# A change to a kernel

A Trainium2 kernel in raw Bass. Each change is traced through the code before it is run; then its result is given, and at the end why.

## The inputs

From the reference program:

~~~python
D_MODEL = 2048
BATCH = 1
SEQ = 256
DEPTH = 1
N_MIXERS = 3
EPS = 1e-6
SB_HEADS = 16
SB_HEAD_DIM = D_MODEL // SB_HEADS
SB_WIDTH = SB_HEADS * SB_HEAD_DIM
Q_BLOCK = 128
GM_CHUNK = 128
GM_GROUPS = 16
GM_WIDTH = D_MODEL
GM_GROUP_DIM = GM_WIDTH // GM_GROUPS
SSD_INNER = 2 * D_MODEL
SSD_HEAD_DIM = 64
SSD_HEADS = SSD_INNER // SSD_HEAD_DIM
SSD_GROUPS = 8
SSD_HPG = SSD_HEADS // SSD_GROUPS
SSD_STATE = 128
SSD_CONV = 4
SSD_CHUNK = 128
SSD_CONV_DIM = SSD_INNER + 2 * SSD_GROUPS * SSD_STATE
SSD_PROJ = SSD_INNER + SSD_CONV_DIM + SSD_HEADS
MLP_HIDDEN = 4 * D_MODEL
N_A = len(range(0, DEPTH, N_MIXERS))
N_B = len(range(1, DEPTH, N_MIXERS))
N_C = len(range(2, DEPTH, N_MIXERS))
DEPTH_2 = 2
MIX = D_MODEL
D_MLA = MIX // 2
D_CONV = MIX - D_MLA
N_HEADS = 8
NOPE_DIM = 128
ROPE_DIM = 64
V_DIM = D_MLA // N_HEADS
QK_DIM = NOPE_DIM + ROPE_DIM
Q_LORA = 512
KV_LORA = 256
ROPE_THETA = 10000.0
CONV_K = 31
_drawn_inputs = setup_inputs
def setup_inputs(seed=0):
    out = dict(first_inputs(seed))
    for name, value in second_inputs(seed + 1).items():
        if name != "x":
            out[name + "_2"] = value
    return out
def setup_inputs(seed=0):
    import zlib
    import numpy as np
    out = dict(_drawn_inputs(seed))
    spreads = {}
    factors = {'norm_mix_g': 3.837,
     'norm_mlp_g': 3.291,
     'sb_q_norm_g': 8.0,
     'sb_k_norm_g': 8.0,
     'ada_b_2': 4.893,
     'norm_g_2': 3.779,
     'q_lat_g_2': 8.0,
     'kv_lat_g_2': 8.0,
     'q_norm_g_2': 8.0,
     'k_norm_g_2': 8.0,
     'glu_b_2': 8.0,
     'dw_b_2': 8.0,
     'conv_ln_g_2': 5.456,
     'conv_ln_b_2': 8.0,
     'b_pw_2': 8.0}
    for name, (base, spread) in spreads.items():
        noise = np.random.default_rng([zlib.crc32(name.encode()), seed]).standard_normal(out[name].shape)
        drawn = base * np.exp(spread * noise) if base else spread * noise
        out[name] = __import__('jax').numpy.asarray(drawn.astype(out[name].dtype))
    for name, factor in factors.items():
        out[name] = (out[name] * factor).astype(out[name].dtype)
    return out
~~~

## The kernel

This version passes the check below. Parts that the changes do not touch are left out, as marked.

~~~python
import numpy as np
import concourse.bass as bass
from concourse import mybir
from contextlib import ExitStack
F32 = mybir.dt.float32
F32R = mybir.dt.float32r
I32 = mybir.dt.int32
ALU = mybir.AluOpType
ACT = mybir.ActivationFunctionType
AXX = mybir.AxisListType.X
K = 1024
EPS = 1e-6
D = 2048
CONVP = 0
class Engine:
    def __init__(self, sem):
        self.sem, self.n, self.seen, self.ops = sem, 0, {}, []
    def wait(self, *tokens):
        for t in tokens:
            if isinstance(t, list):
                self.wait(*t)
            elif t is not None and self.seen.get(t[0], 0) < t[1]:
                self.seen[t[0]] = t[1]
                self.ops.append(lambda e, s=t[0], v=t[1]: e.wait_ge(s, v))
    def do(self, fn, *after, inc=True):
        self.wait(*after)
        if inc:
            self.n += 1
            self.ops.append(lambda e: fn(e).then_inc(self.sem, 1))
            return (self.sem, self.n)
        self.ops.append(fn)
        return None
    def last(self):
        return (self.sem, self.n) if self.n else None
class Slots:
    def __init__(self, n):
        self.n, self.i, self.rel = n, 0, [[] for _ in range(n)]
    def take(self):
        s = self.i % self.n
        self.i += 1
        assert self.rel[s] is not None, "slot still held"
        w, self.rel[s] = self.rel[s], None
        return s, w
    def release(self, s, *tokens):
        self.rel[s] = list(tokens)
def build(nc, A, out):
    ctx = ExitStack()
    with ctx:
        sem = lambda n: ctx.enter_context(nc.semaphore(n))
        PE, SC, VE, PO, SP = (Engine(sem("s_" + n)) for n in ("pe", "act", "dve", "pool", "sp"))
        base = 16512
        at = [base]
        def put(name, shape, dt=F32, off=None):
            size = int(np.prod(shape[1:])) * 4
            if off is None:
# ... lines 56 to 62 stand in the diff
        X = put("X", [128, 2, D])
        oA = at[0]
        AH = put("AH", [128, 16, 256], F32R)
        AL = put("AL", [128, 16, 256], F32R)
        oBH = at[0]
        BH = put("BH", [128, 16, 256], F32R)
# ... lines 69 to 76 stand in the diff
        CS = put("CS", [128, 2, 2, 32])
# ... lines 78 to 84 stand in the diff
        assert oS + 9152 + 44 * K <= 229344, (229344 - oS) / K
        IDN = CST[:, 0:128]
        MS = CST[:, 128:256]
        UN = CST[:, 256:384]
        NG = CST[:, 384:512]
        NM = CST[:, 512:640]
        ONE = CST[:, 640:768]
        INVF = CST[:, 768:800]
        MH = CST[:, 800:801]
        N = put("N", [128, 2, D], off=oS)
        QK = put("QK", [128, 2, 2, 512], off=oS)
        SQ = put("SQ", [128, 1024], off=oS + 8 * K)
        V1 = put("V1", [128, 2, 512], off=oS + 12 * K)
        QT1 = put("QT1", [128, 2, 4, 256], off=oS + 16 * K)
        TL = put("TL", [128, 4, 384], off=oS + 24 * K)
        TA = put("TA", [128, 4, 384], off=oS + 30 * K)
        TN = put("TN", [128, 4, 384], off=oS + 36 * K)
        ACC2 = put("ADA", [128, 2, 1024], off=oS + 44 * K)
        RN = put("RN", [128, 2, 2, 512], off=oS + 16 * K)
        VR = put("VR", [128, 3, 128], off=oS + 24 * K)
        DR = put("DR", [31, 2, 1024], off=oS + 26 * K)
        PI = put("PI", [128, 2], I32, off=oS + 34 * K)
        AG = put("AG", [128, 8, 64], off=oS + 35 * K)
        UT = put("UT", [128, 8, 286], off=oS)
        LNS = put("LNS", [128, 4, 256], off=oS)
        o2 = oS + 9152
        SMG = put("SMG", [128, 2, 1024], off=o2)
        SCG = put("SCG", [128, 2, 1024], off=o2 + 8 * K)
        KLH = put("KLH", [128, 2, 256], F32R, off=o2 + 16 * K)
        KLL = put("KLL", [128, 2, 256], F32R, off=o2 + 18 * K)
        KV = put("KV", [128, 2, 512], off=o2 + 20 * K)
        QN = put("QN", [128, 2, 384], off=o2 + 24 * K)
        QR = put("QR", [128, 4, 64], off=o2 + 27 * K)
        KR2 = put("KR2", [128, 4, 64], off=o2 + 28 * K)
        TT = put("TTr", [128, 4, 512], off=o2 + 29 * K)
        SCO = put("SCO", [128, 2, 384], off=o2 + 37 * K)
# ... lines 121 to 124 left out
        ULL = put("ULL", [128, 8, 256], F32R, off=oA + 8 * K)
# ... lines 126 to 129 left out
        UG = put("UG", [128, 2, 512], off=oBH + 4 * K)
        CA = put("CA", [128, 8, 256], off=oBH + 8 * K)
        NQ = put("NQ", [128, 2, 512], off=oBL)
        NK = put("NK", [128, 2, 256], off=oBL + 4 * K)
        QLH = put("QLH", [128, 4, 256], F32R, off=oBL + 8 * K)
        QLL = put("QLL", [128, 4, 256], F32R, off=oBL + 12 * K)
# ... lines 136 to 149 stand in the diff
            return VE.do(lambda e: e.tensor_copy(o, i), *w)
        def act(o, i, f, *w, **k):
            return SC.do(lambda e: e.activation(o, i, f, **k), *w)
        def tt(E, o, a, b, op, *w):
            return E.do(lambda e: e.tensor_tensor(o, a, b, op), *w)
        def ts(E, o, a, s1, s2, op0, op1, *w):
            if s2 is None:
                return E.do(lambda e: e.tensor_scalar(o, a, s1, None, op0), *w)
            return E.do(lambda e: e.tensor_scalar(o, a, s1, s2, op0, op1), *w)
        def stt(o, a, s, b, op0, op1, *w):
            return VE.do(lambda e: e.scalar_tensor_tensor(out=o, in0=a, scalar=s, in1=b, op0=op0, op1=op1), *w)
        def red(o, a, op, *w):
            return VE.do(lambda e: e.tensor_reduce(o, a, AXX, op), *w)
        def mm(o, l, r, st, sp, *w, inc=False, **k):
            return PE.do(lambda e: e.matmul(o, l, r, start=st, stop=sp, **k), *w, inc=inc)
        def tr(o, i, ident, *w, inc=False):
            return PE.do(lambda e: e.transpose(o, i, ident), *w, inc=inc)
        def power(o, ms, n, *w):
            return tt(PO, o, ms, MH.to_broadcast([128, n]), ALU.pow, *w)
# ... lines 169 to 173 left out
        def flip(src, kts, wsrc, done, H, L, evac, *w):
            b, pb, wb = bank()
            for i, kt in enumerate(kts):
                for t in range(2):
                    last = tr(pb[:, (2 * i + t) * 128:(2 * i + t + 1) * 128], src(kt, t), IDN, wb, wsrc, c_tok,
                              inc=(i == 1 and t == 1))
            fs, wf = f_slots.take()
            f = FB[:, fs, :]
            te = evac(f, pb, kts, [last, wf])
            t_slots.release(b, te)
            tl = split(f, fs, te, H, L, *w)
# ... lines 185 to 195 stand in the diff
                return te
            return go
        def plain(f, pb, kts, w):
# ... lines 199 to 270 stand in the diff
                self.end, self.last_unit, self.pair = None, None, {}
        plan = []
        def unit(g, c, src, r0, k0, nk, c0, w, st, sp):
            plan.append(dict(g=g, c=c, src=src, r0=r0, k0=k0, nk=nk, c0=c0, w=w, st=st, sp=sp))
        jobs = []
        def spawn(gen):
            jobs.append(gen)
# ... lines 278 to 283 left out
        raw_sem = [sem(f"s_raw{i}") for i in range(NR)]
# ... lines 285 to 287 left out
        def issue_dma():
# ... lines 289 to 294 left out
            SP.wait(raw_free.get(i - NR))
            if kind == "w":
                dst = RAW[:, s, 0:u["nk"] * u["w"]].rearrange("p (k n) -> p k n", k=u["nk"])
                src = u["src"][u["r0"]:u["r0"] + 128 * u["nk"], u["c0"]:u["c0"] + u["w"]].rearrange("(k p) n -> p k n", p=128)
            else:
                l, pc, kt = u
                dst = RAW[:, s, :]
                src = A["ada_w_2"][l, kt * 128:(kt + 1) * 128, pc * 1024:(pc + 1) * 1024]
            SP.ops.append(lambda e: e.dma_start(dst, src).then_inc(raw_sem[s], 16))
        ada_slots = Slots(2)
        ada = dict(tok=None, slot=0, w=None)
        mod_tok = {}
        def ada_reduce(l, pc, slot, tok):
            b, pb, wb = bank()
            for j in range(8):
# ... lines 310 to 316 stand in the diff
        def take_item():
            i = state["item"]
            state["item"] += 1
            kind, u = items[i]
            s = i % NR
            there = (raw_sem[s], 16 * (i // NR + 1))
            if kind == "a":
                l, pc, kt = u
                if kt == 0:
                    ada["slot"], ada["w"] = ada_slots.take()
# ... lines 327 to 333 stand in the diff
                raw_free[i] = t
                if kt == 15:
                    spawn(ada_reduce(l, pc, ada["slot"], t))
            else:
                n = u["nk"] * u["w"]
                h, wh = hl_slots.take()
                r, H, L = RAW[:, s, 0:n], WH[:, h, 0:n], WL[:, h, 0:n]
                th = copy_act(H, r, there, wh)
                tl = tt(VE, L, r, H.bitcast(F32), ALU.subtract, there, th)
# ... lines 343 to 346 left out
        def run():
# ... lines 348 to 352 left out
            for i, u in enumerate(plan):
# ... lines 354 to 359 left out
                if u["st"]:
# ... lines 361 to 364 left out
                    PE.wait(wp)
# ... lines 366 to 373 left out
                PE.wait(th, tl)
                for k in range(u["nk"]):
                    kt = u["k0"] + k
                    PE.wait(g.tok[kt])
                    wh, wl = WH[:, h, k * W:(k + 1) * W], WL[:, h, k * W:(k + 1) * W]
                    for t in range(2):
                        o = P[:, 2 * p + t, 0:W]
                        xh, xl = g.H[:, kt, t * 128:(t + 1) * 128], g.L[:, kt, t * 128:(t + 1) * 128]
                        end = k == u["nk"] - 1
# ... lines 383 to 385 left out
                hl_slots.release(h, last)
                g.end = last
                if u["sp"]:
                    spawn(g.done(u["c"], p, last))
                pump()
                if g.fence and i + 1 < len(plan) and u is g.last_unit:
# ... lines 392 to 417 stand in the diff
        def qkv_done(c, p, tok):
# ... lines 419 to 425 stand in the diff
                spawn(sb_heads(j, 1))
# ... lines 427 to 433 stand in the diff
            o = 8 + 24 * kind
            q = red(ST[:, o:o + 8], SQ[:, :].rearrange("p (a d) -> p a d", d=128), ALU.add, q)
            q = ts(VE, ST[:, o + 8:o + 16], ST[:, o:o + 8], 1.0 / 128, EPS, ALU.mult, ALU.add, q)
            yield
            q = power(ST[:, o + 16:o + 24], ST[:, o + 8:o + 16], 8, q)
            q = tt(PO, n8, n8, ST[:, o + 16:o + 24].rearrange("p (a b) -> p a b", b=1).to_broadcast([128, 8, 128]), ALU.mult, q)
            yield
            sc = GQ[:, 0:1] if kind == 0 else col["sb_k_norm_g"]
            for hp in range(2):
                b, pb, wb = bank()
                for h in range(2):
# ... lines 445 to 451 stand in the diff
            qkt["T"][kind] = te
        tl_rel = [None, None]
        def sb_heads(j, hp):
            while None in qkt["T"]:
                yield
            sl, t1s, nls = [], [], []
            for i in range(2):
                h, s = 2 * hp + i, 2 * hp + i
                b, pb, wb = bank()
# ... lines 461 to 499 left out
            fs, wf = f_slots.take()
            te = copy_act(FB[:, fs, :], pb, last, wf)
            t_slots.release(b, te)
            kt = 4 * j + 2 * hp
            tl = split(FB[:, fs, :], fs, te, BH[:, kt:kt + 2, :].rearrange("p a b -> p (a b)"), BL[:, kt:kt + 2, :].rearrange("p a b -> p (a b)"))
            g_wo.tok[kt] = g_wo.tok[kt + 1] = tl
# ... lines 506 to 526 stand in the diff
            for i in (0, 2):
                k = 4 * cc + i
                last, tl = flip(lambda kt, t: RN[:, s, t, (kt - 4 * cc) * 128:(kt - 4 * cc + 1) * 128], (k, k + 1), te, m2[e].tok,
                                m2[e].H[:, k:k + 2, :].rearrange("p a b -> p (a b)"), m2[e].L[:, k:k + 2, :].rearrange("p a b -> p (a b)"),
                                squared, free)
                if i == 2:
                    rn_slots.release(s, last)
                yield
        g_m1.done = m1_done
        def layer(l):
            gz = Gemm(AH, AL, None)
            gq = Gemm(QLH, QLL, None)
            gk = Gemm(KLH, KLL, None)
            gp = Gemm(ULH, ULL, None)
            go = Gemm(BH, BL, None)
# ... lines 542 to 554 stand in the diff
                pp = [P[:, 2 * p, :], P[:, 2 * p + 1, :]]
                if c in (0, 2):
                    for t in range(2):
                        te = copy_act(UV[:, t, :], pp[t], tok, T.get("uvr"))
                    pairs.release(p, te)
                    T["uv"] = te
                    return
                if c in (1, 3):
# ... lines 563 to 568 left out
                    for i in range(4):
                        ct = 4 * j + i
                        b, pb, wb = bank()
# ... lines 572 to 574 left out
                        fs, wf = f_slots.take()
                        ta = act(FB[:, fs, 0:256], pb[:, 256:512], ACT.Sigmoid, last, wf, bias=bg[:, 8 + ct:9 + ct])
                        tb = stt(UT[:, ct, 30:286], pb[:, 0:256], bg[:, ct:ct + 1], FB[:, fs, 0:256], ALU.add, ALU.mult, ta, T["pad"])
                        f_slots.release(fs, tb)
                        t_slots.release(b, tb)
                        conv[ct] = tb
# ... lines 581 to 587 stand in the diff
                        te = copy_act(NQ[:, t, :], pp[t], tok)
                    pairs.release(p, te)
                    yield from latent(NQ, 512, te, 6, gq, QLH, QLL, cgl("q_lat_g_2", 4))
                    return
                if c == 5:
                    for t in range(2):
# ... lines 594 to 622 left out
            def latent(NAT, n, te, o, g, H, L, gain):
                for t in range(2):
                    fs, wf = f_slots.take()
                    q = act(FB[:, fs, 0:n], NAT[:, t, :], ACT.Square, te, wf, accum_out=ST[:, o + t:o + t + 1])
                    f_slots.release(fs, q)
                q = ts(VE, ST[:, o + 2:o + 4], ST[:, o:o + 2], 1.0 / n, EPS, ALU.mult, ALU.add, q)
                q = power(ST[:, o + 4:o + 6], ST[:, o + 2:o + 4], 2, q)
                yield
                for t in range(2):
                    q2 = ts(VE, NAT[:, t, :], NAT[:, t, :], ST[:, o + 4 + t:o + 5 + t], None, ALU.mult, None, q)
# ... lines 633 to 655 stand in the diff
                    last = mm(pb[:, 0:256], ONE, CA[:, ct, :], ct == 0, ct == 7, wb, T["conv"], inc=(ct == 7))
                mu = LNS[:, 0, :]
                t = ts(VE, mu, pb[:, 0:256], 1.0 / 1024, None, ALU.mult, None, last)
                t_slots.release(b, t)
                t = tt(VE, CA[:, :, :], CA[:, :, :], LNS[:, 0:1, :].to_broadcast([128, 8, 256]), ALU.subtract, t)
                yield
                b, pb, wb = bank()
                for cp in range(4):
# ... lines 664 to 675 stand in the diff
                    fs, wf = f_slots.take()
                    for i in range(2):
# ... lines 678 to 684 stand in the diff
            def q_done(g, p, tok):
                while att.get("busyq"):
                    yield
                att["busyq"] = True
                for t in range(2):
                    te = copy_act(QN[:, t, :], P[:, 2 * p + t, 0:384], tok, att.get("rq"))
                pairs.release(p, te)
                for t in range(2):
                    fs, wf = f_slots.take()
# ... lines 694 to 705 left out
            def kv_done(g, p, tok):
# ... lines 707 to 794 left out
                fs, wf = f_slots.take()
                f = FB[:, fs, :]
                for t in range(2):
                    for h in range(2):
                        s = slice((2 * t + h) * 128, (2 * t + h + 1) * 128)
                        te = stt(f[:, s], pb[:, s], ST[:, 52 + 2 * h + t:53 + 2 * h + t], SMG[:, t, (2 * g + h) * 128:(2 * g + h + 1) * 128],
                                 ALU.mult, ALU.mult, last, wf, ri, T["g", 6 + g // 2])
                t_slots.release(b, te)
                yield
                flast, tl = flip(lambda kt, t: f[:, (2 * t + kt - 2 * g) * 128:(2 * t + kt - 2 * g + 1) * 128], (2 * g, 2 * g + 1), te, go.tok,
                                 BH[:, 2 * g:2 * g + 2, :].rearrange("p a b -> p (a b)"), BL[:, 2 * g:2 * g + 2, :].rearrange("p a b -> p (a b)"),
                                 plain)
# ... lines 807 to 813 stand in the diff
                yield from layernorm()
                for j in range(4):
                    b, pb, wb = bank()
                    for i in range(4):
                        gc = MOD[:, l, 32 + 4 * j + i:33 + 4 * j + i].to_broadcast([128, 128])
                        last = mm(pb[:, i * 128:(i + 1) * 128], gc, IDN, True, True, wb, inc=(i == 3))
# ... lines 820 to 822 left out
            def p_done(c, p, tok):
# ... lines 824 to 827 left out
                for i in (0, 2):
                    k = 8 + 4 * c + i
                    T["mp"], _ = flip(lambda kt, t: MP[:, t, (kt - 8 - 4 * c) * 128:(kt - 7 - 4 * c) * 128], (k, k + 1), te, go.tok,
                                      BH[:, k:k + 2, :].rearrange("p a b -> p (a b)"), BL[:, k:k + 2, :].rearrange("p a b -> p (a b)"), plain)
                    if i == 0:
                        yield
            def o_done(c, p, tok):
                for t in range(2):
# ... lines 836 to 844 stand in the diff
                    SP.ops.append(lambda e: e.dma_start(out[0].rearrange("(t p) d -> p t d", p=128)[:, :, c * 512:(c + 1) * 512],
                                                        X[:, :, c * 512:(c + 1) * 512]).then_inc(s_out, 16))
                return
                yield
            def bias(o, c):
# ... lines 850 to 880 left out
            o_units(1, (8, 10, 12, 14))
            o_units(0, (0, 2, 4, 6))
            o_units(1, (0, 2, 4, 6))
            for c in (2, 3):
                o_units(c, (8, 10, 12, 14, 0, 2, 4, 6))
# ... lines 886 to 891 stand in the diff
        for j in range(4):
            for kind in range(3):
                for k in range(0, 16, 2):
                    unit(g_qkv, 3 * j + kind, wq, k * 128, k, 2, kind * 2048 + 512 * j, 512, k == 0, k == 14)
        for cs in ((0, 1), (2, 3)):
            for lo, hi in ((0, 12), (12, 16)):
# ... lines 898 to 905 stand in the diff
                    unit(g_m1, 2 * e + c, A["mlp_w_in"][0], k * 128, k, 2, (2 * e + c) * 512, 512, k == 0, k == 14)
        def m2_units(e):
            for c in range(4):
                for k in range(0, 8, 2):
                    unit(m2[e], c, A["mlp_w_out"][0], e * 1024 + k * 128, k, 2, 512 * c, 512, k == 0, k == 6)
        m1_units(0)
        for e in range(1, 8):
            m1_units(e)
            m2_units(e - 1)
        m2_units(7)
        first_end = len(plan)
# ... lines 917 to 935 stand in the diff
        @block.sync
        def _(e):
            for f in SP.ops:
                f(e)
        @block.scalar
        def _(e):
# ... lines 942 to 944 left out
        def _(e):
# ... lines 946 to 986 left out
~~~

## The check

Each version is built for the chip and then run in the instruction-level simulator with its race detector on. The run must end, and the outputs must be finite and agree with the reference within bounds. A version can fail by a data race, a semaphore race, a deadlock, NaN or inf, wrong values, a read of memory that it has not written, or a refusal by the build. The simulator fills memory that was never written with NaN and refuses most reads of bytes that still belong to an earlier tile.

## Change 1, to the kernel above

~~~diff
--- before.py
+++ after.py
@@ -56,7 +56,7 @@
                 off = at[0]
                 at[0] += (size + 31) // 32 * 32
             return nc.alloc_sbuf_tensor_at(name, shape, dt, offset=off)
-        NR, NH, LA = 6, 4, 3
+        NR, NH, LA = 5, 4, 3
         RAW = put("RAW", [128, NR, 1024])
         WH = put("WH", [128, NH, 1024], F32R)
         WL = put("WL", [128, NH, 1024], F32R)
@@ -69,8 +69,9 @@
         oBL = at[0]
         BL = put("BL", [128, 16, 256], F32R)
         FB = put("FB", [128, 4, 512])
+        PB = put("PB", [128, 4, 256])
         CST = put("CST", [128, 6 * 128 + 32 + 1])
-        VC = put("VC", [128, 3 * 128])
+        VC = put("VC", [128, 276])
         DW = put("DW", [128, 2, 8, 31])
         MOD = put("MOD", [128, 2, 48])
         TRG = put("TRG", [128, 4, 64])
@@ -78,7 +79,7 @@
         TQ = put("TQ", [128, 4, 2, 32])
         TK = put("TK", [128, 4, 2, 32])
         CC = put("CC", [128, 16])
-        ST = put("ST", [128, 64])
+        ST = put("ST", [128, 96])
         SCL = put("SCL", [128, 16])
         GQ = put("GQ", [128, 4])
         oS = at[0]
@@ -136,14 +137,11 @@
         P = ctx.enter_context(nc.psum_tensor("P", [128, 8, 512], F32))
         f_slots = Slots(4)
         t_slots = Slots(4)
+        p_slots = Slots(4)
         pairs = Slots(2)
         def bank():
             s, w = t_slots.take()
             return s, P[:, 4 + s, :], w
-        def fence():
-            marks = [e.last() for e in (PE, SC, VE, PO)]
-            for e in (PE, SC, VE, PO):
-                e.wait(*marks)
         def copy_act(o, i, *w):
             return SC.do(lambda e: e.activation(o, i, ACT.Copy), *w)
         def copy_dve(o, i, *w):
@@ -185,11 +183,15 @@
             for kt in kts:
                 done[kt] = tl
             return last, tl
-        def affine(s, b):
+        def affine(s, b, E):
             def go(f, pb, kts, w):
                 for i, kt in enumerate(kts):
                     o, q = f[:, i * 256:(i + 1) * 256], pb[:, i * 256:(i + 1) * 256]
-                    if b is None:
+                    if E is SC and b is None:
+                        te = act(o, q, ACT.Copy, w, scale=s[:, kt:kt + 1])
+                    elif E is SC:
+                        te = act(o, q, ACT.Identity, w, scale=s[:, kt:kt + 1], bias=b[:, kt:kt + 1])
+                    elif b is None:
                         te = ts(VE, o, q, s[:, kt:kt + 1], None, ALU.mult, None, w)
                     else:
                         te = ts(VE, o, q, s[:, kt:kt + 1], b[:, kt:kt + 1], ALU.mult, ALU.add, w)
@@ -199,72 +201,91 @@
             return copy_act(f, pb, w)
         def squared(f, pb, kts, w):
             return act(f, pb, ACT.Square, w)
-        s_c, s_x, s_v, s_br = sem("s_c"), sem("s_x"), sem("s_v"), sem("s_br")
-        c_tok, x_tok = (s_c, 16), (s_x, 16)
-        SP.ops.append(lambda e: e.dma_start(CST[:, :], A["consts"]).then_inc(s_c, 16))
-        SP.ops.append(lambda e: e.dma_start(X[:, :, :], A["x"][0].rearrange("(t p) d -> p t d", p=128)).then_inc(s_x, 16))
-        rows = [[("norm_mix_g", 16), ("norm_mlp_g", 16), ("norm_g_2", 32), ("q_lat_g_2", 8), ("kv_lat_g_2", 4),
+        s_c, s_v, s_g, s_br = sem("s_c"), sem("s_v"), sem("s_g"), sem("s_br")
+        s_x = [sem(f"s_x{c}") for c in range(4)]
+        c_tok = (s_c, 16)
+        x_in = A["x"][0].rearrange("(t p) d -> p t d", p=128)
+        def load_x(c):
+            SP.ops.append(lambda e: e.dma_start(X[:, :, c * 512:(c + 1) * 512], x_in[:, :, c * 512:(c + 1) * 512]).then_inc(s_x[c], 16))
+        SC.ops.append(lambda e: e.dma_start(VR[0:16, 0, :], A["norm_mix_g"].rearrange("a (r p) -> (a r) p", p=128)).then_inc(s_g, 16))
+        SC.ops.append(lambda e: e.dma_start(CST[:, :], A["consts"]).then_inc(s_c, 16))
+        for c in range(4):
+            load_x(c)
+        rows = [[("norm_mlp_g", 16), ("norm_g_2", 32), ("q_lat_g_2", 8), ("kv_lat_g_2", 4),
                  ("conv_ln_g_2", 16), ("conv_ln_b_2", 16), ("sb_q_norm_g", 1), ("sb_k_norm_g", 1),
                  ("q_norm_g_2", 2), ("k_norm_g_2", 2)],
                 [("dw_b_2", 16), ("glu_b_2", 32), ("c_2", 16)], [("ada_b_2", 96)]]
-        col, nrow, nv = {}, [0, 0, 0], 0
-        def vload(dst, src, **k):
-            SC.ops.append(lambda e: e.dma_start(dst, src, **k).then_inc(s_v, 16))
+        col, nrow, vload, at_col = {"norm_mix_g": VC[:, 0:16]}, [16, 0, 0], [], [0, 114, 178]
         for g, names in enumerate(rows):
             for name, n in names:
                 r = nrow[g]
                 src = A[name][:, 0:128] if name in ("q_norm_g_2", "k_norm_g_2") else A[name].rearrange("a (r p) -> (a r) p", p=128)
-                vload(VR[r:r + n, g, :], src)
-                nv += 1
-                col[name] = VC[:, g * 128 + r:g * 128 + r + n]
+                vload.append((VR[r:r + n, g, :], src, {}))
+                col[name] = VC[:, at_col[g] + r:at_col[g] + r + n]
                 nrow[g] = r + n
-        vload(DR[:, :, :], A["dw_w_2"].rearrange("l k c -> k l c"))
-        vload(PI[:, :], A["positions_2"].rearrange("a (t p) -> p (a t)", p=128), allow_slow_non_contiguous=True)
+        assert nrow == [114, 64, 96]
+        vload.append((DR[:, :, :], A["dw_w_2"].rearrange("l k c -> k l c"), {}))
+        vload.append((PI[:, :], A["positions_2"].rearrange("a (t p) -> p (a t)", p=128), {"allow_slow_non_contiguous": True}))
         for l in range(2):
-            vload(TRG[:, 2 * l, :], A["q_norm_g_2"][l:l + 1, 128:192].to_broadcast([128, 64]))
-            vload(TRG[:, 2 * l + 1, :], A["k_norm_g_2"][l:l + 1, 128:192].to_broadcast([128, 64]))
-        nv += 6
-        v_tok = (s_v, 16 * nv)
+            vload.append((TRG[:, 2 * l, :], A["q_norm_g_2"][l:l + 1, 128:192].to_broadcast([128, 64]), {}))
+            vload.append((TRG[:, 2 * l + 1, :], A["k_norm_g_2"][l:l + 1, 128:192].to_broadcast([128, 64]), {}))
+        v_tok = (s_v, 16 * len(vload))
         b, pb, wb = bank()
-        for g in range(3):
-            n = nrow[g]
-            last = tr(pb[:, g * 128:g * 128 + n], VR[0:n, g, :], CST[0:n, 0:n], v_tok, c_tok, inc=(g == 2))
-        for g in range(3):
-            vc_tok = copy_dve(VC[:, g * 128:g * 128 + nrow[g]], pb[:, g * 128:g * 128 + nrow[g]], last)
-        t_slots.release(b, vc_tok)
-        b, pb, wb = bank()
-        for l in range(2):
-            for c in range(8):
-                o = (l * 8 + c) * 31
-                last = tr(pb[:, o:o + 31], DR[0:31, l, c * 128:(c + 1) * 128], CST[0:31, 0:31], v_tok, inc=(l == 1 and c == 7))
-        dw_tok = copy_dve(DW[:, :, :, :].rearrange("p a b c -> p (a b c)"), pb[:, 0:496], last)
-        t_slots.release(b, dw_tok)
-        gq_tok = ts(VE, GQ[:, 0:1], col["sb_q_norm_g"], 128.0 ** -0.5, None, ALU.mult, None, vc_tok)
-        gq_tok = tt(VE, GQ[:, 1:3], col["q_norm_g_2"], col["k_norm_g_2"], ALU.mult, vc_tok)
-        cc_tok = act(CC[:, :], col["c_2"], ACT.Silu, vc_tok)
-        posf, ang, kk = AG[:, 0, 0:2], AG[:, 1, :], AG[:, 2, :]
-        t0 = copy_dve(posf, PI[:, :], v_tok)
-        for t in range(2):
-            t1 = ts(VE, ang[:, 32 * t:32 * t + 32], INVF, posf[:, t:t + 1], None, ALU.mult, None, t0, c_tok)
-        t1 = ts(VE, kk, ang, float(np.float32(1 / (2 * np.pi))), None, ALU.mult, None, t1)
-        t1 = ts(VE, kk, kk, 12582912.0, None, ALU.add, None, t1)
-        t1 = ts(VE, kk, kk, -12582912.0, None, ALU.add, None, t1)
-        r1, cur = 2 * np.pi, ang
-        for i in range(3):
-            part = np.float32(r1)
-            if i < 2:
-                part = np.uint32(part.view(np.uint32) & np.uint32(0xFFFF8000)).view(np.float32)
-            r1 -= float(part)
-            t1 = stt(AG[:, 3 + i, :], kk, -float(part), cur, ALU.mult, ALU.add, t1)
-            cur = AG[:, 3 + i, :]
-        t1 = ts(VE, cur, cur, float(np.float32(3.1415925)), float(np.float32(-3.1415925)), ALU.min, ALU.max, t1)
-        sv = CS[:, 1, :, :].rearrange("p t f -> p (t f)")
-        cv = CS[:, 0, :, :].rearrange("p t f -> p (t f)")
-        ta = act(sv, cur, ACT.Sin, t1)
-        t2 = ts(VE, AG[:, 6, :], cur, -1.0, None, ALU.mult, None, t1)
-        t2 = tt(VE, AG[:, 7, :], cur, AG[:, 6, :], ALU.max, t2)
-        t2 = ts(VE, AG[:, 6, :], AG[:, 7, :], -1.0, float(np.float32(np.pi / 2)), ALU.mult, ALU.add, t2)
-        cs_tok = act(cv, AG[:, 6, :], ACT.Sin, t2)
+        last = tr(pb[:, 0:16], VR[0:16, 0, :], CST[0:16, 0:16], (s_g, 16), c_tok, inc=True)
+        mg_tok = copy_dve(VC[:, 0:16], pb[:, 0:16], last)
+        t_slots.release(b, mg_tok)
+        C = {}
+        def load_vectors():
+            for dst, src, k in vload:
+                SC.ops.append(lambda e, dst=dst, src=src, k=k: e.dma_start(dst, src, **k).then_inc(s_v, 16))
+            SC.ops.append(lambda e: e.preload_act_table_set("silu_and_others"))
+            yield
+            yield
+            yield
+            yield
+            b, pb, wb = bank()
+            for g in range(3):
+                n = nrow[g]
+                last = tr(pb[:, g * 128:g * 128 + n], VR[0:n, g, :], CST[0:n, 0:n], v_tok, c_tok, wb, inc=(g == 2))
+            copy_dve(VC[:, 16:114], pb[:, 16:114], last)
+            copy_dve(VC[:, 114:178], pb[:, 128:192], last)
+            C["vc"] = vc_tok = copy_dve(VC[:, 178:274], pb[:, 256:352], last)
+            t_slots.release(b, vc_tok)
+            C["cc"] = act(CC[:, :], col["c_2"], ACT.Silu, vc_tok)
+            ts(VE, GQ[:, 0:1], col["sb_q_norm_g"], 128.0 ** -0.5, None, ALU.mult, None, vc_tok)
+            C["gq"] = tt(VE, GQ[:, 1:3], col["q_norm_g_2"], col["k_norm_g_2"], ALU.mult, vc_tok)
+            b, pb, wb = bank()
+            for l in range(2):
+                for c in range(8):
+                    o = (l * 8 + c) * 31
+                    last = tr(pb[:, o:o + 31], DR[0:31, l, c * 128:(c + 1) * 128], CST[0:31, 0:31], wb, v_tok, inc=(l == 1 and c == 7))
+            C["dw"] = copy_dve(DW[:, :, :, :].rearrange("p a b c -> p (a b c)"), pb[:, 0:496], last)
+            t_slots.release(b, C["dw"])
+            yield
+            posf, ang, kk = AG[:, 0, 0:2], AG[:, 1, :], AG[:, 2, :]
+            t0 = copy_dve(posf, PI[:, :], v_tok)
+            for t in range(2):
+                t1 = ts(VE, ang[:, 32 * t:32 * t + 32], INVF, posf[:, t:t + 1], None, ALU.mult, None, t0, c_tok)
+            t1 = ts(VE, kk, ang, float(np.float32(1 / (2 * np.pi))), None, ALU.mult, None, t1)
+            t1 = ts(VE, kk, kk, 12582912.0, None, ALU.add, None, t1)
+            t1 = ts(VE, kk, kk, -12582912.0, None, ALU.add, None, t1)
+            r1, cur = 2 * np.pi, ang
+            for i in range(3):
+                part = np.float32(r1)
+                if i < 2:
+                    part = np.uint32(part.view(np.uint32) & np.uint32(0xFFFF8000)).view(np.float32)
+                r1 -= float(part)
+                t1 = stt(AG[:, 3 + i, :], kk, -float(part), cur, ALU.mult, ALU.add, t1)
+                cur = AG[:, 3 + i, :]
+            t1 = ts(VE, cur, cur, float(np.float32(3.1415925)), float(np.float32(-3.1415925)), ALU.min, ALU.max, t1)
+            sv = CS[:, 1, :, :].rearrange("p t f -> p (t f)")
+            cv = CS[:, 0, :, :].rearrange("p t f -> p (t f)")
+            act(sv, cur, ACT.Sin, t1)
+            t2 = ts(VE, AG[:, 6, :], cur, -1.0, None, ALU.mult, None, t1)
+            t2 = tt(VE, AG[:, 7, :], cur, AG[:, 6, :], ALU.max, t2)
+            t2 = ts(VE, AG[:, 6, :], AG[:, 7, :], -1.0, float(np.float32(np.pi / 2)), ALU.mult, ALU.add, t2)
+            C["cs"] = act(cv, AG[:, 6, :], ACT.Sin, t2)
+            SC.ops.append(lambda e: e.preload_act_table_set("natural_log_exp_and_others"))
         class Gemm:
             def __init__(self, H, L, done):
                 self.H, self.L, self.done, self.tok, self.bias, self.fence = H, L, done, {}, None, None
@@ -310,7 +331,7 @@
                 last = mm(pb[:, j:j + 1], ACC2[:, slot, j * 128:(j + 1) * 128], ONE[:, 0:1], True, True, wb, tok, c_tok, inc=(j == 7))
             ada_slots.release(slot, last)
             o = 8 * pc
-            te = tt(VE, MOD[:, l, o:o + 8], pb[:, 0:8], col["ada_b_2"][:, 48 * l + o:48 * l + o + 8], ALU.add, last, vc_tok)
+            te = tt(VE, MOD[:, l, o:o + 8], pb[:, 0:8], col["ada_b_2"][:, 48 * l + o:48 * l + o + 8], ALU.add, last, C["vc"])
             t_slots.release(b, te)
             mod_tok[l] = te
             yield
@@ -327,7 +348,7 @@
                 acc = ACC2[:, ada["slot"], :]
                 sc = CC[:, kt:kt + 1]
                 if kt == 0:
-                    t = ts(VE, acc, RAW[:, s, :], sc, None, ALU.mult, None, there, ada["w"], cc_tok)
+                    t = ts(VE, acc, RAW[:, s, :], sc, None, ALU.mult, None, there, ada["w"], C["cc"])
                 else:
                     t = stt(acc, RAW[:, s, :], sc, acc, ALU.mult, ALU.add, there, ada["tok"])
                 ada["tok"] = t
@@ -392,26 +413,47 @@
                     g.fence()
             while jobs:
                 pump()
-        xs = {}
-        def xw():
-            return [x_tok] + list(xs.values())
+        xs = {(c, t): (s_x[c], 16) for c in range(4) for t in range(2)}
+        rms = {}
+        def x_square(c):
+            for t in range(2):
+                fs, wf = f_slots.take()
+                q = act(FB[:, fs, :], X[:, t, c * 512:(c + 1) * 512], ACT.Square, xs[(c, t)], wf, rms.get("used"),
+                        accum_out=ST[:, 64 + 4 * t + c:65 + 4 * t + c])
+                f_slots.release(fs, q)
+            rms[c] = q
+            if all(i in rms for i in range(4)):
+                q = red(ST[:, 72:74], ST[:, 64:72].rearrange("p (a b) -> p a b", b=4), ALU.add, [rms.pop(i) for i in range(4)])
+                q = ts(VE, ST[:, 72:74], ST[:, 72:74], 1.0 / D, EPS, ALU.mult, ALU.add, q)
+                rms["tok"] = power(ST[:, 74:76], ST[:, 72:74], 2, q, c_tok, rms.get("read"))
+        def x_flip(dst, gain, c, *w):
+            for k in (4 * c, 4 * c + 2):
+                last, tl = flip(lambda kt, tk: X[:, tk, kt * 128:(kt + 1) * 128], (k, k + 1), [xs[(c, 0)], xs[(c, 1)]], dst.tok,
+                                dst.H[:, k:k + 2, :].rearrange("p a b -> p (a b)"), dst.L[:, k:k + 2, :].rearrange("p a b -> p (a b)"),
+                                affine(gain, None, VE), *w)
+                rms["fliptok"] = last
+                yield
+        def x_start():
+            VE.wait(mg_tok)
+            for c in range(4):
+                for _ in x_flip(g_qkv, col["norm_mix_g"], c, mg_tok):
+                    pass
+            for c in range(4):
+                x_square(c)
+            yield
         def xprep(dst, scale, bias, *w):
-            fence()
-            ta = act(N[:, 0, :], X[:, 0, :], ACT.Square, xw(), accum_out=ST[:, 0:1])
-            tb = VE.do(lambda e: e.tensor_tensor_reduce(out=N[:, 1, :], in0=X[:, 1, :], in1=X[:, 1, :], scale=1.0, scalar=0.0,
-                                                       op0=ALU.mult, op1=ALU.add, accum_out=ST[:, 1:2]), xw())
-            t = ts(VE, ST[:, 2:4], ST[:, 0:2], 1.0 / D, EPS, ALU.mult, ALU.add, ta, tb)
-            t = power(ST[:, 4:6], ST[:, 2:4], 2, t, c_tok)
+            t = rms["tok"]
             nt = {}
             for j in range(4):
                 for tk in range(2):
-                    nt[j] = ts(VE, N[:, tk, j * 512:(j + 1) * 512], X[:, tk, j * 512:(j + 1) * 512], ST[:, 4 + tk:5 + tk], None,
-                               ALU.mult, None, t)
+                    nt[j] = ts(VE, N[:, tk, j * 512:(j + 1) * 512], X[:, tk, j * 512:(j + 1) * 512], ST[:, 74 + tk:75 + tk], None,
+                               ALU.mult, None, t, xs[(j, tk)], *w)
                 for k in (4 * j, 4 * j + 2):
                     last, tl = flip(lambda kt, tk: N[:, tk, kt * 128:(kt + 1) * 128], (k, k + 1), nt[j], dst.tok,
                                     dst.H[:, k:k + 2, :].rearrange("p a b -> p (a b)"), dst.L[:, k:k + 2, :].rearrange("p a b -> p (a b)"),
-                                    affine(scale, bias), *w)
-            fence()
+                                    affine(scale, bias, SC), *w)
+            rms["used"] = rms["read"] = nt[3]
+            rms["n"] = last
             yield
         qkt = dict(nat=[None, None], T=[None, None], rT=[None, None], V=None, rV=None)
         wo_tok = {}
@@ -419,7 +461,7 @@
             j, kind = c // 3, c % 3
             if kind == 2:
                 for t in range(2):
-                    te = copy_act(V1[:, t, :], P[:, 2 * p + t, :], tok, qkt["rV"])
+                    te = act(V1[:, t, :], P[:, 2 * p + t, :], ACT.Copy, tok, qkt["rV"], rms["tok"], scale=ST[:, 74 + t:75 + t])
                 pairs.release(p, te)
                 qkt["V"] = te
                 spawn(sb_heads(j, 0))
@@ -427,7 +469,8 @@
                 return
             nat = QK[:, kind, :, :].rearrange("p t n -> p (t n)")
             for t in range(2):
-                te = copy_act(QK[:, kind, t, :], P[:, 2 * p + t, :], tok, qkt["nat"][kind])
+                te = act(QK[:, kind, t, :], P[:, 2 * p + t, :], ACT.Copy, tok, qkt["nat"][kind], rms["tok"], scale=ST[:, 74 + t:75 + t])
+            rms["read"] = te
             pairs.release(p, te)
             n8 = nat.rearrange("p (a d) -> p a d", d=128)
             q = tt(PO, SQ[:, :], nat, nat, ALU.mult, te)
@@ -445,7 +488,7 @@
                     for t in range(2):
                         last = tr(pb[:, (2 * h + t) * 128:(2 * h + t + 1) * 128], QK[:, kind, t, (2 * hp + h) * 128:(2 * hp + h + 1) * 128],
                                   IDN, wb, q, inc=(h == 1 and t == 1))
-                te = act(QT1[:, kind, 2 * hp:2 * hp + 2, :].rearrange("p a b -> p (a b)"), pb, ACT.Copy, last, gq_tok, vc_tok,
+                te = act(QT1[:, kind, 2 * hp:2 * hp + 2, :].rearrange("p a b -> p (a b)"), pb, ACT.Copy, last, C["gq"], C["vc"],
                          qkt["rT"][kind], scale=sc)
                 t_slots.release(b, te)
             qkt["nat"][kind] = last
@@ -506,21 +549,30 @@
         def add_x(c, p, tok):
             for t in range(2):
                 o = X[:, t, c * 512:(c + 1) * 512]
-                te = tt(VE, o, o, P[:, 2 * p + t, :], ALU.add, tok, xs.get((c, t)), x_tok)
+                te = tt(VE, o, o, P[:, 2 * p + t, :], ALU.add, tok, xs[(c, t)], rms.get("fliptok"))
                 xs[(c, t)] = te
             pairs.release(p, te)
             return
             yield
+        def wo_done(c, p, tok):
+            yield from add_x(c, p, tok)
+            x_square(c)
+            VE.wait(C["vc"])
+            yield from x_flip(g_m1, col["norm_mlp_g"], c, g_qkv.end)
+        def last_m2_done(c, p, tok):
+            yield from add_x(c, p, tok)
+            x_square(c)
         g_qkv = Gemm(AH, AL, qkv_done)
-        g_wo = Gemm(BH, BL, add_x)
+        g_wo = Gemm(BH, BL, wo_done)
         g_m1 = Gemm(AH, AL, None)
         rn_slots = Slots(2)
-        m2 = [Gemm(BH[:, 8 * (e % 2):8 * (e % 2) + 8, :], BL[:, 8 * (e % 2):8 * (e % 2) + 8, :], add_x) for e in range(8)]
+        m2 = [Gemm(BH[:, 8 * (e % 2):8 * (e % 2) + 8, :], BL[:, 8 * (e % 2):8 * (e % 2) + 8, :], add_x if e < 7 else last_m2_done) for e in range(8)]
         def m1_done(c, p, tok):
             e, cc = c // 2, c % 2
             s, ws = rn_slots.take()
             for t in range(2):
-                te = act(RN[:, s, t, :], P[:, 2 * p + t, :], ACT.Relu, tok, ws)
+                te = act(RN[:, s, t, :], P[:, 2 * p + t, :], ACT.Relu, tok, ws, rms["tok"], scale=ST[:, 74 + t:75 + t])
+            rms["read"] = te
             pairs.release(p, te)
             free = m2[e - 2].end if e >= 2 else g_wo.end
             yield
@@ -542,13 +594,14 @@
             T = {}
             cgl = lambda name, n: col[name][:, n * l:n * l + n]
             def start():
-                t = stt(SCL[:, :], MOD[:, l, 16:32], 1.0, cgl("norm_g_2", 16), ALU.add, ALU.mult, mod_tok[l], vc_tok, PE.last())
-                yield from xprep(gz, SCL, MOD[:, l, 0:16])
-                T["pad"] = VE.do(lambda e: e.memset(UT[:, :, 0:30], 0.0))
+                t = stt(SCL[:, :], MOD[:, l, 16:32], 1.0, cgl("norm_g_2", 16), ALU.add, ALU.mult, mod_tok[l], C["vc"], scl.get("r"))
+                SC.wait(t, C["vc"])
+                yield from xprep(gz, SCL, MOD[:, l, 0:16], gz_free[l]())
+                T["pad"] = VE.do(lambda e: e.memset(UT[:, :, 0:30], 0.0), rms["n"])
                 for tab, gi in ((TQ, 2 * l), (TK, 2 * l + 1)):
                     for i, (gs, f) in enumerate(((0, 0), (32, 1), (32, 0), (0, 1))):
                         T["tab"] = tt(PO, tab[:, i, :, :], CS[:, f, :, :],
-                                      TRG[:, gi:gi + 1, gs:gs + 32].to_broadcast([128, 2, 32]), ALU.mult, cs_tok, v_tok)
+                                      TRG[:, gi:gi + 1, gs:gs + 32].to_broadcast([128, 2, 32]), ALU.mult, C["cs"], v_tok)
             uv = {}
             conv = {}
             def z_done(c, p, tok):
@@ -581,7 +634,7 @@
                         if i % 2:
                             yield
                     T["uvr"] = last
-                    spawn(convolve(range(4 * j, 4 * j + 4)))
+                    spawn(convolve(range(4 * j, 4 * j + 4), (3, 6, 7)))
                     return
                 if c == 4:
                     for t in range(2):
@@ -633,23 +686,30 @@
                 yield
                 for k in range(0, n // 128, 2):
                     flip(lambda kt, t: NAT[:, t, kt * 128:(kt + 1) * 128], (k, k + 1), q2, g.tok,
-                         H[:, k:k + 2, :].rearrange("p a b -> p (a b)"), L[:, k:k + 2, :].rearrange("p a b -> p (a b)"), affine(gain, None))
+                         H[:, k:k + 2, :].rearrange("p a b -> p (a b)"), L[:, k:k + 2, :].rearrange("p a b -> p (a b)"), affine(gain, None, SC))
                     yield
-            def convolve(cts):
-                per = 2
+            def convolve(cts, pool):
+                while cts[0] and "conv0" not in T:
+                    yield
                 ctok = {}
                 for k in range(31):
                     for ct in cts:
-                        x, w = UT[:, ct, k:k + 256], DW[:, l, ct, k:k + 1]
-                        if k == 0:
-                            ctok[ct] = ts(VE, CA[:, ct, :], x, w, cgl("dw_b_2", 8)[:, ct:ct + 1], ALU.mult, ALU.add, conv[ct], dw_tok)
+                        x, w, cb = UT[:, ct, k:k + 256], DW[:, l, ct, k:k + 1], cgl("dw_b_2", 8)[:, ct:ct + 1]
+                        if ct in pool and k == 0:
+                            ctok[ct] = act(CA[:, ct, :], x, ACT.Identity, conv[ct], C["dw"], scale=w, bias=cb)
+                        elif ct in pool:
+                            s, wp = p_slots.take()
+                            ta = act(PB[:, s, :], x, ACT.Copy, conv[ct], C["dw"], wp, scale=w)
+                            ctok[ct] = tt(PO, CA[:, ct, :], CA[:, ct, :], PB[:, s, :], ALU.add, ta, ctok[ct])
+                            p_slots.release(s, ctok[ct])
+                        elif k == 0:
+                            ctok[ct] = ts(VE, CA[:, ct, :], x, w, cb, ALU.mult, ALU.add, conv[ct], C["dw"])
                         else:
                             ctok[ct] = stt(CA[:, ct, :], x, w, CA[:, ct, :], ALU.mult, ALU.add, ctok[ct])
                     yield
-                for ct in cts:
-                    conv["d", ct] = ctok[ct]
-                if all(("d", ct) in conv for ct in range(8)):
-                    T["conv"] = [conv["d", ct] for ct in range(8)]
+                T["conv0" if cts[0] == 0 else "conv1"] = list(ctok.values())
+                if cts[0]:
+                    T["conv"] = T["conv0"] + T["conv1"]
             def layernorm():
                 b, pb, wb = bank()
                 for ct in range(8):
@@ -664,12 +724,20 @@
                     fs, wf = f_slots.take()
                     q = act(FB[:, fs, :], CA[:, 2 * cp:2 * cp + 2, :].rearrange("p a b -> p (a b)"), ACT.Square, t, wf)
                     for i in range(2):
-                        last = mm(pb[:, 0:256], ONE, FB[:, fs, i * 256:(i + 1) * 256], cp == 0 and i == 0, cp == 3 and i == 1, wb, q, inc=(i == 1))
+                        for tk in range(2):
+                            last = mm(pb[:, tk:tk + 1], FB[:, fs, i * 256 + tk * 128:i * 256 + (tk + 1) * 128], ONE[:, 0:1],
+                                      cp == 0 and i == 0 and tk == 0, cp == 3 and i == 1 and tk == 1, wb, q,
+                                      inc=(i == 1 and tk == 1), skip_group_check=True)
                     f_slots.release(fs, last)
-                q = ts(VE, LNS[:, 1, :], pb[:, 0:256], 1.0 / 1024, EPS, ALU.mult, ALU.add, last)
+                q = ts(VE, ST[:, 76:78], pb[:, 0:2], 1.0 / 1024, EPS, ALU.mult, ALU.add, last)
                 t_slots.release(b, q)
-                q = power(LNS[:, 2, :], LNS[:, 1, :], 256, q)
-                yield
+                q = power(ST[:, 78:80], ST[:, 76:78], 2, q)
+                yield
+                b, pb, wb = bank()
+                for t in range(2):
+                    last = mm(pb[:, t * 128:(t + 1) * 128], ST[:, 78 + t:79 + t].to_broadcast([128, 128]), IDN, True, True, wb, q, inc=(t == 1))
+                q = copy_dve(LNS[:, 2, :], pb[:, 0:256], last)
+                t_slots.release(b, q)
                 q = tt(VE, CA[:, :, :], CA[:, :, :], LNS[:, 2:3, :].to_broadcast([128, 8, 256]), ALU.mult, q)
                 lg, lb = cgl("conv_ln_g_2", 8), cgl("conv_ln_b_2", 8)
                 for cp in range(4):
@@ -678,7 +746,7 @@
                         ct = 2 * cp + i
                         te = act(FB[:, fs, i * 256:(i + 1) * 256], CA[:, ct, :], ACT.Silu, q, wf, scale=lg[:, ct:ct + 1], bias=lb[:, ct:ct + 1])
                     tl = split(FB[:, fs, :], fs, te, ULH[:, 2 * cp:2 * cp + 2, :].rearrange("p a b -> p (a b)"),
-                               ULL[:, 2 * cp:2 * cp + 2, :].rearrange("p a b -> p (a b)"))
+                               ULL[:, 2 * cp:2 * cp + 2, :].rearrange("p a b -> p (a b)"), gz.end)
                     gp.tok[2 * cp] = gp.tok[2 * cp + 1] = tl
                     yield
             att = dict(q=[], k=[], free_nat=None, freeT=None, freeKV=None)
@@ -807,7 +875,7 @@
                 f_slots.release(fs, flast)
                 att["busyk"] = False
             def after_z():
-                fence()
+                SC.wait(gz.end)
                 SC.ops.append(lambda e: e.dma_start(BR[0:1, :], A["b_pw_2"][l:l + 1, :]).then_inc(s_br, 16))
                 while "conv" not in T:
                     yield
@@ -836,9 +904,11 @@
                     fs, wf = f_slots.take()
                     te = tt(VE, FB[:, fs, :], P[:, 2 * p + t, :], G[:, c * 512:(c + 1) * 512], ALU.mult, tok, T["G", c], wf)
                     o = X[:, t, c * 512:(c + 1) * 512]
-                    xs[(c, t)] = tx = tt(PO, o, o, FB[:, fs, :], ALU.add, te, xs[(c, t)])
+                    xs[(c, t)] = tx = tt(PO, o, o, FB[:, fs, :], ALU.add, te, xs[(c, t)], rms["n"])
                     f_slots.release(fs, tx)
                 pairs.release(p, te)
+                if l == 0:
+                    x_square(c)
                 if l == 1:
                     for t in range(2):
                         SP.wait(xs[(c, t)])
@@ -886,6 +956,8 @@
             go.last_unit = plan[-1]
             return start, go
         s_out = sem("s_out")
+        scl = {}
+        gz_free = {}
         UTk = put("UTk", [128, 128], off=oBL + 6 * K)
         RT = put("RT", [128, 256], off=oBL + 6 * K + 512)
         wq, wo = A["sb_w_qkv"][0], A["sb_w_o"][0]
@@ -898,8 +970,6 @@
                 for c in cs:
                     for k in range(lo, hi, 2):
                         unit(g_wo, c, wo, k * 128, k, 2, 512 * c, 512, k == 0, k == 14)
-        g_wo.last_unit = plan[-1]
-        g_wo.fence = lambda: spawn(xprep(g_m1, col["norm_mlp_g"], None))
         def m1_units(e):
             for c in range(2):
                 for k in range(0, 16, 2):
@@ -917,19 +987,22 @@
         m2[7].last_unit = plan[-1]
         start0, go0 = layer(0)
         start1, go1 = layer(1)
+        gz_free[0] = lambda: g_m1.end
+        gz_free[1] = lambda: go0.end
         m2[7].fence = lambda: spawn(start0())
         go0.fence = lambda: spawn(start1())
         adas = [(l, pc, kt) for l in range(2) for pc in range(6) for kt in range(16)]
         for i, u in enumerate(plan):
             items.append(("w", u))
-            if 8 <= i < first_end and i % 2 == 1 and adas:
+            if 12 <= i < first_end and i % 2 == 1 and adas:
                 items.append(("a", adas.pop(0)))
             if i == first_end - 8:
                 items += [("a", a) for a in adas]
                 adas = []
         for _ in range(NR):
             issue_dma()
-        spawn(xprep(g_qkv, col["norm_mix_g"], None, vc_tok))
+        spawn(x_start())
+        spawn(load_vectors())
         run()
         SP.ops.append(lambda e: e.wait_ge(s_out, 64))
         block = ctx.enter_context(nc.Block())
~~~

### Trace

**Step 1, the hunks in order.**
- NR goes from 6 to 5. PB (4 slots of 256) is added, VC shrinks to 276, ST grows to 96.
- `p_slots` is added. `fence()` is removed.
- `affine` gains an engine argument.
- Setup: `s_g`, four `s_x`, a two-stage vector load, VC repacked, two activation-table preloads.
- Ada work reads `C["vc"]` and `C["cc"]`.
- `x_square`, `x_flip`, `x_start`; `xprep` loses its fences. ST[64:80] is new.
- `qkv_done` and `m1_done` apply the row scale on ScalarE.
- `add_x`, `wo_done` and `last_m2_done` change.
- Layer start waits `gz_free`. The convolution is split over VectorE and ScalarE plus GpSimd.
- Layernorm variance goes to a [128,2] PSUM output, then is broadcast.
- `after_z` waits only `gz.end`. `o_done` squares X when `l == 0`.
- Ada items start at 12.

**Step 2, space.** RAW loses 4096 bytes, PB adds 4·256·4 = 4096, VC loses 108·4 = 432, ST adds 128. The net is −304, so the `229344` assert is no tighter.

**Step 3, VC packing.** Group 0 starts at row 16: 16+16+32+8+4+16+16+1+1+2+2 = 114. Group 1 is 16+32+16 = 64, columns 114 to 177. Group 2 is 96, columns 178 to 273. The copies take pb 16:114, 128:192 and 256:352 into those ranges. VR rows 0 to 15 of group 0 come from the `s_g` DMA, which PE has already waited for. `v_tok` is 16 times the full count of loads, so no partial count is trusted.

**Step 4, do the C entries exist when the builder reads them?** `load_vectors` sets vc, cc and gq on its fifth step. The `pump` body is left out. At one job step per unit, with `x_start` taking two turns, the fifth step falls near unit 5. Ada items start after plan index 13, and `qkv_done(0)` is spawned after unit 7. A lookahead of 3 stays behind that.

**Step 5, start.** `x_flip` reads X after `xs[(c, 0)]`, a DMA token at 16 on its own semaphore. Its gain VC[:, 0:16] is written by VectorE, and `VE.wait(mg_tok)` covers the read. The squares follow in the same first step, so `rms["tok"]` exists before any `qkv_done`. Scaling rows after the product equals scaling before it. For the Relu the factor is positive, so squaring later gives the same value.

**Step 6, ST[64:76] reuse.** First round: ScalarE writes 64..71, VectorE reduces, GpSimd writes 74:76. Second round: the ScalarE square waits `xs[(c, t)]`, a VectorE add later than the reduce. The power waits a reduce that waits ScalarE squares, issued after the V copy of c = 11. `rms["read"]` misses that V copy, but this strict-FIFO chain orders it. In the third round (`last_m2_done`) the same holds after the m1 Relus. In the fourth, xs comes from GpSimd, and `rms["used"]` = `nt[3]` covers the reduce.

**Step 7, X.** May `add_x` overwrite X while PE still transposes it? It waits `rms["fliptok"]`, the latest transpose, and PE completes in order. The ScalarE square also reads X: m2[0]'s product needs RN, made on ScalarE after `rms["tok"]`, so `tok` covers it. In `o_done`, GpSimd writes X after `te` and `rms["n"]`; `te` is VectorE, later than its N copies.

**Step 8, AH/AL after the fences.** `wo_done` writes AH for g_m1 while wo is still running. wo reads BH, and the flip carries `g_qkv.end`, final once wo units run. `x_square(3)` precedes the flips of kt 12..15, so every `m1_done` sees the new `rms["tok"]`.

**Step 9, N at oS..oS+16K.** Layer 0 waits `g_m1.end`. QK and V1 are read by PE before that, and SQ's last reader is a VectorE reduce ahead of the one behind `rms["tok"]`, which VectorE waits for before it writes N. In layer 1, N covers UT, LNS and part of SMG. `go0.end` is behind every layer-0 matmul, and `rms["tok"]` depends on all four `o_done` squares, hence on all GpSimd adds and the VectorE reads of G. `spawn(g.done(...))` precedes `g.fence()`, so with a first-in queue `o_done(3)` runs before `start1`; the queue is unseen. `T["pad"]` waits `rms["n"]`, so the memset follows the N transposes.

**Step 10, VR, DR and AG under TL, TA and TN.** PE reads VR and DR, and ScalarE's last Sin reads AG[6] at oS+36.5K, inside TN. The TL/TA/TN writers are left out. `sb_heads` starts after q, k and v exist, products of later PE and ScalarE work.

**Step 11, affine on ScalarE.** SCL comes from VectorE; `SC.wait(t, C["vc"])` precedes it, and t waited `mod_tok[l]`. `scl.get("r")` is None in the printed lines; the layer-1 write of SCL comes after VectorE waited on much later ScalarE tokens in layer 0.

**Step 12, convolution.** Tile 3: k = 0 is a ScalarE write to CA after `conv[3]`. For k = 1 slot 0 has no wait, ScalarE writes PB, and GpSimd adds after `ta` and `ctok`. At k = 5 slot 0 waits the GpSimd add of k = 1. k = 30 ends the same way. All operands are SBUF, legal for GpSimd. The second range waits for `"conv0"`. `T["conv"]` holds eight tokens. LNS overwrites UT only after the ONE product waited on them, and each GpSimd token includes its ScalarE read of UT.

**Step 13, variance.** The first product has start true at column 0 and clears the bank's bits. Column 1's first product has start false and meets clear bits, so it overwrites, as the PSUM page of the Trainium skill states; cp 1..3 accumulate. M is 128 tokens and N is 1. The broadcast product gives out[m, n] = ST[n], matching LNS[:, 2, :]. Its two start-true outputs use disjoint finished columns, so clearing bits harms no data.

**Step 14, `after_z`.** ULL now waits `gz.end`, since it lies over AH/AL. The BR load follows `SC.wait(gz.end)`; BR's placement is left out, but its earlier PE readers precede that token.

**Step 15, slots held over a yield.** The attention tail holds one FB slot across `yield`, while layernorm takes four in one step. Could "slot still held" fire with the later convolution finish? Both pieces stood there before; only the interleaving moves, and it depends on left-out lines. This stays open. `preload_act_table_set` is likewise a call whose checks are not shown.

**Step 16, weighing.** No printed line gives a certain fault. The riskiest new access is VectorE writing N in layer 1 without a full fence; `t = rms["tok"]` with `gz_free[l]()` closes it. The residual risk is a builder assert or an ordering in unseen lines. The forecast is a pass.

Verdict before the run: it passes the check (chance of passing: 75 in 100).

### Result

The version passed the check.

## Why change 1 passed

A near version failed with a data race:

~~~text
RaceCondition: Single-core race (core 0)
READ(VC_60) without proper synchronization with prior op WRITE(VC_60) which is DVE instruction #1, but this READ is only synchronized with DVE instructions through #0.
Prior Instruction I-5090 : DVE TensorCopy wait:S[s_pe]>=1 out=[dt.float32@VC_60_set:[[276, 128], [1, 16]]] in=[dt.float32@P_set+2048:[[4096, 128], [1, 16]]]  update:S[s_dve]++1
[cut]
~~~

From that version to this one:

~~~diff
--- before.py
+++ after.py
@@ -435,4 +435,5 @@
                 yield
         def x_start():
+            VE.wait(mg_tok)
             for c in range(4):
                 for _ in x_flip(g_qkv, col["norm_mix_g"], c, mg_tok):
@@ -557,5 +558,6 @@
             yield from add_x(c, p, tok)
             x_square(c)
-            yield from x_flip(g_m1, col["norm_mlp_g"], c, g_qkv.end, C["vc"])
+            VE.wait(C["vc"])
+            yield from x_flip(g_m1, col["norm_mlp_g"], c, g_qkv.end)
         def last_m2_done(c, p, tok):
             yield from add_x(c, p, tok)
@@ -594,5 +596,5 @@
             def start():
                 t = stt(SCL[:, :], MOD[:, l, 16:32], 1.0, cgl("norm_g_2", 16), ALU.add, ALU.mult, mod_tok[l], C["vc"], scl.get("r"))
-                rms["scl"] = t
+                SC.wait(t, C["vc"])
                 yield from xprep(gz, SCL, MOD[:, l, 0:16], gz_free[l]())
                 T["pad"] = VE.do(lambda e: e.memset(UT[:, :, 0:30], 0.0), rms["n"])
~~~

The weak place is the gain read in `x_flip`. `flip` hands its extra `*w` only to `split(f, fs, te, H, L, *w)`; the evacuation is called as `evac(f, pb, kts, [last, wf])`. So `mg_tok`, passed to `x_flip`, never guards the `affine` op that reads `s[:, kt:kt + 1]` on VectorE. That op comes after `mg_tok = copy_dve(VC[:, 0:16], pb[:, 0:16], last)` on the same engine (the start of `run` is left out, so what stands between them is not shown), and the first banks it uses carry no wait on that copy.

`VE.wait(mg_tok)` puts the wait ahead of it. The near version lacked it. The message names the write, 16 columns of `VC_60`, DVE #1, unawaited; the reader is cut, and is likely the first `affine` op. The rule: a same-engine VectorE read-after-write needs a wait or an explicit drain, and the Trainium skill reports that a `[P,1]` scalar operand read by the very next VectorE op, with no semaphore between, comes back stale.

In the kernel before the change, `xprep` opened with `fence()`, which made VectorE wait on its own last op. The other two edits name tokens ahead of other reads: `VE.wait(C["vc"])` for `norm_mlp_g`, and `SC.wait(t, C["vc"])` for `SCL` and `MOD`, now read on ScalarE. Whether either was needed is not run separately.

On a chip. No chip run of this version is shown, and a pass in the simulator leaves that open.

The trace in hindsight. Step 5 decided it: "`VE.wait(mg_tok)` covers the read". It does not say that `flip` would drop the token, and step 16 ranks another access as riskiest. Step 11 treats the ScalarE site; no step treats `VE.wait(C["vc"])` in `wo_done`.

Step 2 is false in "The net is −304": `put` rounds up to 32 bytes, so VC goes from 1536 to 1120 (−416), ST adds 128, and the net is −288. The conclusion stands. Step 14 is loose in "it lies over AH/AL": `ULL` is 8K at `oA + 8 * K` and `AH` is 16K at `oA`, so `ULL` lies over `AH` alone; the wait on `gz.end` is right all the same.

Steps 4, 9, 10, 14 and 15 rested on left-out lines (`pump`, the G, TL/TA/TN and BR code, the slot interleaving). The pass settles for the checker step 15's "slot still held" doubt and the job orders in steps 4 and 9.

To carry over. When a full fence is replaced by tokens passed to a helper, follow each token to the instruction that reads the guarded bytes, including a VectorE op reading a scalar column that VectorE itself has just written.
